# A change to a kernel

A Trainium2 kernel in raw Bass. Each change is traced through the code before it is run; then its result is given, and at the end why.

## The inputs

From the reference program:

~~~python
D_MODEL = 1024
BATCH = 1
SEQ = 256
DEPTH = 2
SSM_WIDTH = D_MODEL // 2
SSM_GROUP = 16
SSM_GROUPS = SSM_WIDTH // SSM_GROUP
SSM_STATE = 64
ATTN_WIDTH = D_MODEL - SSM_WIDTH
ATTN_HEAD_DIM = 64
ATTN_HEADS = ATTN_WIDTH // (2 * ATTN_HEAD_DIM)
IN_COLS = SSM_WIDTH + 3 * ATTN_WIDTH
D_FF = 2752
N_EXPERTS = 8
TOP_K = 2
D_FF_EXPERT = 3584
N_DENSE = (DEPTH + 1) // 2
N_MOE = DEPTH // 2
Q_BLOCK = 128
NORM_EPS = 1e-6
STEP_MIN = 1e-3
STEP_MAX = 1e-1
kernel_name = "hymba_style_s5_diffattn_moe_encoder"
~~~

The reference program's inputs, by name, type and shape:

~~~text
x: float32 [1, 256, 1024]
g_mix: float32 [2, 1024]
w_in: float32 [2, 1024, 2048]
ssm_lambda_re: float32 [2, 2, 32, 64]
ssm_lambda_im: float32 [2, 2, 32, 64]
ssm_log_step: float32 [2, 2, 32]
ssm_b_re: float32 [2, 2, 32, 64, 16]
ssm_b_im: float32 [2, 2, 32, 64, 16]
ssm_c_re: float32 [2, 2, 32, 16, 64]
ssm_c_im: float32 [2, 2, 32, 16, 64]
ssm_d: float32 [2, 512]
w_glu: float32 [2, 512, 512]
b_glu: float32 [2, 512]
g_ssm_out: float32 [2, 512]
lambda_q1: float32 [2, 64]
lambda_k1: float32 [2, 64]
lambda_q2: float32 [2, 64]
lambda_k2: float32 [2, 64]
g_subln: float32 [2, 128]
w_out: float32 [2, 1024, 1024]
g_ffn: float32 [2, 1024]
dense_w_gate: float32 [1, 1024, 2752]
dense_w_up: float32 [1, 1024, 2752]
dense_w_down: float32 [1, 2752, 1024]
w_router: float32 [1, 1024, 8]
b_router: float32 [1, 8]
moe_w_gate: float32 [1, 8, 1024, 3584]
moe_w_up: float32 [1, 8, 1024, 3584]
moe_w_down: float32 [1, 8, 3584, 1024]
g_final: float32 [1024]
~~~

## The kernel

This version passes the check below. Parts that the changes do not touch are left out, as marked.

~~~python
import math
from contextlib import ExitStack
import numpy as np
import concourse.bass as bass
from concourse import mybir
ALU = mybir.AluOpType
ACT = mybir.ActivationFunctionType
F32 = mybir.dt.float32
F32R = mybir.dt.float32r
I32 = mybir.dt.int32
U32 = mybir.dt.uint32
AX = mybir.AxisListType
P = 128
D = 1024
KT = D // P
SEQ = 256
TT = SEQ // P
DEPTH = 2
SW = 512
FT = SW // P
GROUP, STATE = 16, 64
NG = SW // GROUP
GP = NG // 2
ST = GP * 2
PAIRS = GP // 2
NCH = SEQ // 2
HEADS, HD = 4, 64
# ... lines 28 to 32 left out
RING = 6
AHEAD = 4
SKIP = 3
LENT = (2, 5)
PLACE = (0, 1, 4, 2, 3, 5)
CAP = P
EPS = 1e-6
ROUND = 1.5 * 2.0 ** 23
INV2PI = 1.0 / (2.0 * math.pi)
TWOPI = 6.283185
GELU_C = math.sqrt(2.0 / math.pi)
LINIT = [0.8 - 0.6 * math.exp(-0.3 * i) for i in range(DEPTH)]
SLOPES = [2.0 ** (-8.0 * (h + 1) / HEADS) for h in range(HEADS)]
C_ID, C_ONE, C_TRI, C_T, C_E8, C_DIST = 0, 128, 256, 384, 512, 528
# ... lines 47 to 66 stand in the diff
            work += [(f"map{h}.{m}", "A") for m in range(2)]
        elif at == T_TURN:
# ... lines 69 to 82 stand in the diff
    FIRST.setdefault(_s, _i)
RING0, RINGN = 4, 4
SCATTER = (4, 5, 7, 4)
LAST = NE - 1
NOROW = LAST * CAP
FULL = SEQ * 2 // (CAP + 1)
def unit(l, stage, k=0):
    return l * UL + FIRST[stage] + k
def emptied(u):
    who = UNITS[u % UL][1]
    return who, (u // UL) * sum(w == who for _, w in UNITS) + sum(w == who for _, w in UNITS[:u % UL + 1])
def bank(u):
    return RING0 + u % RINGN
def pieces_before(m):
    return 3 * NC_D + 3 * NC_E * m
def encoder(nc, x, consts, rows, params, bmat, cmat, dmat, wmix, wglu, wrouter, wffn, tokens, results, out):
    with ExitStack() as ctx:
# ... lines 100 to 104 left out
        ps = ctx.enter_context(nc.psum_tensor("ps", [P, 8, 512], F32))
        X = sb("X", [P, TT, D])
        hn = sb("hn", [P, TT, D])
        hT = sb("hT", [P, KT, SEQ])
        raw = sb("raw", [P, RING, PIECE])
        cst = sb("cst", [P, C_DIST])
        exact = sb("exact", [P, P + TT * SEQ], F32R)
        par = sb("par", [P, DEPTH, Q_N])
        wr = sb("wr", [P, KT, NE])
# ... lines 114 to 123 left out
        xh = sb("xh", [P, KT, SEQ], F32R)
        xl = sb("xl", [P, KT, SEQ], F32R)
        hidh = sb("hidh", [P, 2, SEQ], F32R)
        hidl = sb("hidl", [P, 2, SEQ], F32R)
        hv = sb("hv", [P, 2, HC])
        pick = sb("pick", [P, 2, TT, CAP])
        wT = sb("wT", [P, SEQ])
        ybuf = sb("ybuf", [P, D])
        scope[0].close()
        scope[0] = ctx
        bw = sb("bw", [P, PAIRS, 2, 2, P])
        cw = sb("cw", [P, 2, ST, 64])
        loc = sb("loc", [P, PAIRS, P])
        phase = sb("phase", [P, 2, SEQ])
        turns = sb("turns", [P, 2, 2, SEQ])
        trig = sb("trig", [P, 3, 3, SEQ])
# ... lines 140 to 144 left out
        uT = sb("uT", [P, FT, SEQ])
        yq = uT
        qk = sb("qk", [P, 2, HEADS, SEQ])
        mixw = sb("mixw", [P, 2, KT, 512])
        cyt = sb("cyt", [P, KT + 2 * FT, SEQ])
        half = [hT[:, 4 * k:4 * k + 4].rearrange("p f t -> p (f t)") for k in range(2)]
        lent = raw[:, PLACE[LENT[0]]:PLACE[LENT[-1]] + 1].rearrange("p b n -> p (b n)")
        def part(at, *shape):
            names = "abcd"[:len(shape)]
            sizes = dict(zip(names, shape))
            flat = lent[:, at * SEQ:at * SEQ + math.prod(shape) * SEQ]
            return flat.rearrange(f"p ({' '.join(names)} t) -> p {' '.join(names)} t", **sizes)
        ri2 = part(0, 2)
# ... lines 158 to 166 stand in the diff
        wg = qk[:].rearrange("p a (f b) t -> p (a f) (b t)", b=2)
        cat, yt, th = cyt[:, 0:KT], cyt[:, KT:KT + FT], cyt[:, KT + FT:KT + 2 * FT]
        bt = cyt[:].rearrange("p (k r) (d m) -> p k r d m", k=PAIRS, d=2)
        bth = cyt[:].rearrange("p (k r) (d a j h) -> p k r d a j h", k=PAIRS, d=2, a=2, j=2)
        ident = cst[:, C_ID:C_ID + P]
        ones = cst[:, C_ONE:C_ONE + P]
        identr, distr = exact[:, 0:P], exact[:, P:P + TT * SEQ]
        names = """in_x0 in_x1 in_cst in_par in_b in_c in_glu in_wr out_done unit_done emptied_act emptied_dve act_chain
            dve_chain sumsq rstd hn_ready small_act small_dve cw_ready phase_ready frac_ready trig_ready bu_ready
            bu_read bu_turned ri_ready scanned summed c_done gin gtanh g_ready gss_done gss_root qs_ready
            score_ready sums_ready diag_ready normed cat_ready hi_done lo_done piece_done xh_done xl_done silu_done
            hv_ready turned hid_hi hid_lo dense_added lg_done routed_exp ex_done picked weighed gathered wt_done
# ... lines 179 to 181 left out
            result_added final_gain""".split()
# ... lines 183 to 186 left out
        def chunk(l, k):
            return 6 * l + k
        def last_use(c):
            return unit(c // 6, "zu", 1) if c % 6 == 0 else unit(c // 6, f"zqkv{2 * (c % 6) - 1}")
        def mix_wait(eng, c):
            eng.wait_ge(mix_full[c % 2], 16 * (c // 2 + 1))
        class Stack:
# ... lines 194 to 202 left out
            def chunk(self, c, g):
                return self.m * NC_E + g * 2 + (self.c0 + c)
# ... lines 205 to 207 left out
            def walk(self, eng, step):
                order = [("A", 0), ("B", 0)]
                for c in range(1, self.n):
                    order += [("A", c), ("B", c), ("D", c - 1)]
                order.append(("D", self.n - 1))
# ... lines 213 to 229 left out
        def _(sp):
# ... lines 231 to 234 left out
            def mix(l, k):
                c = chunk(l, k)
                if k >= 2:
                    sp.wait_ge(s["unit_done"], last_use(c - 2) + 1)
                sp.dma_start(mixw[:, c % 2], wmix[l, k]).then_inc(mix_full[c % 2], 16)
            def glu(l):
                sp.wait_ge(s["unit_done"], unit(l, f"map{HEADS - 1}.1") + 1)
                sp.dma_start(wg, wglu[l]).then_inc(s["in_glu"], 16)
            def spread_u(l):
                sp.wait_ge(s["u_zero"], l + 1)
                sp.wait_ge(s["emptied_act"], emptied(unit(l, "zu", 1))[1])
# ... lines 246 to 255 left out
            def gather_y(l, ft):
# ... lines 257 to 260 left out
                for b in range(2):
                    for a in range(2):
                        for j in range(2):
                            at, to = 64 * a + 32 * j, 32 * (2 * b + a)
                            sp.dma_start(yq[to:to + 32, ft, j * NCH:(j + 1) * NCH],
                                         th[at:at + 32, ft, b * NCH:(b + 1) * NCH]).then_inc(s["in_yq_last" if ft == FT - 1 else "in_yq"], 16)
            def mixer(l, ahead, returned):
                mix(l, 0)
                sp.dma_start(cyt[:], bmat[l]).then_inc(s["in_b"], 16)
# ... lines 270 to 273 left out
                sp.dma_start(loc[:], dmat[l]).then_inc(s["in_d"], 16)
# ... lines 275 to 282 left out
                glu(l)
# ... lines 284 to 294 left out
            first = [((q + SKIP) % RING, q) for q in range(RING)]
            mixer(0, [f for f in first if f[0] not in LENT], [f for f in first if f[0] in LENT])
# ... lines 297 to 306 left out
            sp.dma_start(results[NOROW:NOROW + 1], rows[0:1, 2 * D:3 * D]).then_inc(s["y_out"], 16)
# ... lines 308 to 329 left out
        def _(pool):
            pool.dma_start(identr, consts[:, C_ID:C_ID + P]).then_inc(s["in_exact"], 16)
            pool.dma_start(distr, consts[:, C_DIST:C_DIST + TT * SEQ]).then_inc(s["in_exact"], 16)
            for l in range(DEPTH):
                for i in range(GP):
# ... lines 335 to 339 left out
                    nc.gpsimd.tensor_tensor(ro[:, b, 0], st[:, n % 3], trig[:, n % 3, 0:1, :].to_broadcast([P, 2, SEQ]),
# ... lines 341 to 347 left out
            pool.dma_start(ybuf[:], rows[:, 0:D]).then_inc(s["gain_in"], 16)
# ... lines 349 to 366 left out
            pool.dma_start(half[0], rows[:, D:2 * D]).then_inc(s["final_gain"], 16)
        @block.scalar
        def _(act):
            chain = [0]
            def link(ins):
                chain[0] += 1
                ins.then_inc(s["act_chain"], 1)
                act.wait_ge(s["act_chain"], chain[0])
# ... lines 375 to 378 left out
            def norm_roots(m, tokens_ready):
                act.wait_ge(s["dve_chain"], 1)
                nc.scalar.activation(col[:, 89:90], col[:, 17:18], ACT.Sqrt)
                for t in range(TT):
# ... lines 383 to 385 left out
                    nc.scalar.activation(col[:, 8 + t:9 + t], col[:, 4 + t:5 + t], ACT.Sqrt).then_inc(s["small_act"], 1)
# ... lines 387 to 391 left out
            def ffn_roots(l):
                act.wait_ge(s["frstd"], l + 1)
                nc.scalar.activation(col[:, 8:10], col[:, 4:6], ACT.Sqrt).then_inc(s["small_act"], 1)
            def norm_empty(l, stage, gain):
                for k in (1, 3):
                    full(unit(l, stage, k))
                    for j in range(2):
                        f = 2 * k + j
                        ins = nc.scalar.activation(hT[:, f, :], ps[:, bank(unit(l, stage, k)), j * 256:j * 256 + 256],
                                                   ACT.Copy, scale=par[:, l, gain + f:gain + f + 1])
                    ins.then_inc(s["emptied_act"], 1)
            def phases(l, i):
# ... lines 404 to 407 left out
                for d in range(2):
                    turn = small[:, 4, 2 * i + d:2 * i + d + 1]
                    c = slice(d * NCH, (d + 1) * NCH)
                    nc.scalar.activation(phase[:, 0, c], cst[:, C_T:C_T + NCH], ACT.Copy, scale=turn)
# ... lines 412 to 415 left out
            def nearest(l, i):
# ... lines 417 to 419 left out
                nc.scalar.activation(turns[:, i % 2], phase[:], ACT.Copy, bias=ROUND).then_inc(s["phase_ready"], 1)
# ... lines 421 to 434 left out
            def attention(l, h, at):
                if at == T_EXP:
                    if h >= 2:
                        full(unit(l, f"turn{h - 2}"))
                    for m in range(2):
                        act.wait_ge(s["score_ready"], 2 * (HEADS * l + h) + m + 1)
                        pb = ps[:, bank(unit(l, f"map{h}.{m}"))]
                        for q in range(TT):
                            c = 4 * (h % 2) + 2 * m + q
                            ins = nc.scalar.activation(S[:, h % 2, m, q], pb[:, q * SEQ:(q + 1) * SEQ], ACT.Exp,
                                                       bias=col[:, 64 + c:65 + c], scale=-SLOPES[h],
                                                       accum_out=col[:, 72 + c:73 + c])
                        ins.then_inc(s["emptied_act"], 1)
                elif at == T_DIAG:
                    act.wait_ge(s["sums_ready"], HEADS * l + h + 1)
                    if h:
                        full(unit(l, f"turn{h - 1}"))
                    for m in range(2):
                        for q in range(TT):
                            c = 80 + 4 * (h % 2) + 2 * m + q
                            ins = nc.scalar.activation(diag[:, m, q], ident, ACT.Copy, scale=col[:, c:c + 1])
                    ins.then_inc(s["diag_ready"], 1)
                elif at == T_TURN:
                    u = unit(l, f"turn{h}")
                    full(u)
                    nc.scalar.activation(AT, ps[:, bank(u)].rearrange("p (k t) -> p k t", k=TT),
                                         ACT.Copy).then_inc(s["emptied_act"], 1)
                elif at == T_OUT:
# ... lines 463 to 469 stand in the diff
                act.wait_ge(raw_full[slot], stack.loads(j, g))
                at_least(act, "piece_done", q - (RING - 1))
                nc.scalar.activation(wh[slot], raw[:, PLACE[slot]], ACT.Copy).then_inc(s["hi_done"], 1)
            def stream(stack, nt, more, hooks=None, middle=None):
                w = nt * P
                def hidden_upper(c, g):
                    act.wait_ge(s["turned"], stack.chunk(c, g) + 1)
                    nc.scalar.activation(hidh[:, :, 0:w], ps[:, 6, 0:2 * w].rearrange("p (a t) -> p a t", a=2),
                                         ACT.Copy).then_inc(s["hid_hi"], 1)
                def step(j, g, kind, c):
                    if j == 3 * stack.n - 1:
# ... lines 481 to 485 left out
                    if kind == "A" and c:
                        hidden_upper(c - 1, g)
                    if kind == "B":
                        k = stack.chunk(c, g)
# ... lines 490 to 502 left out
            for l in range(DEPTH):
# ... lines 504 to 519 left out
                for k in range(2):
                    u = unit(l, "zu", k)
                    full(u)
                    nc.scalar.activation(uT[:, 2 * k:2 * k + 2, :], ps[:, bank(u)].rearrange("p (a t) -> p a t", a=2),
                                         ACT.Copy).then_inc(s["emptied_act"], 1)
                for k in range(PAIRS):
                    u = unit(l, "bt", k)
                    full(u)
                    nc.scalar.activation(bw[:, k], ps[:, bank(u)].rearrange("p (r d m) -> p r d m", r=2, d=2),
                                         ACT.Copy).then_inc(s["emptied_act"], 1)
                phases(l, 1)
                trigs(l, 0, lambda: nearest(l, 1))
                for i in range(STEPS):
                    if i + 2 < GP:
                        phases(l, i + 2)
                        trigs(l, i + 1, lambda: nearest(l, i + 2))
# ... lines 536 to 549 stand in the diff
                            else:
# ... lines 551 to 562 stand in the diff
                            if i == HEAD_AT[h] + at:
                                attention(l, h, at)
                    if i % 4 == 1 and 1 < i < GP + 2:
                        gelu_tanh(l, i // 4 - 1)
                stack = Stack(None if l == 0 else 0)
                act.wait_ge(s["c_done"], GP * (l + 1))
                upper(stack, 0, 0)
                upper(stack, 1, 0)
                for k in range(2):
                    u = unit(l, "glu", k)
                    full(u)
                    for j in range(2):
                        f = 2 * k + j
                        ins = nc.scalar.activation(th[:, f], ps[:, bank(u), j * 256:j * 256 + 256], ACT.Tanh,
                                                   bias=col[:, 20 + f:21 + f], scale=0.25)
                    ins.then_inc(s["emptied_act"], 1)
                act.wait_ge(s["gss_done"], l + 1)
                nc.scalar.activation(col[:, 32:34], ps[:, 2, 0:TT], ACT.Sqrt, bias=col[:, 19:20],
                                     scale=1.0 / SW).then_inc(s["gss_root"], 1)
                ffn_squares(l)
                if l == 0:
                    for k in range(4):
                        u = unit(l, "fnorm", k)
                        full(u)
                        for j in range(2):
                            f = 2 * k + j
                            ins = nc.scalar.activation(xh[:, f], ps[:, bank(u), j * 256:j * 256 + 256], ACT.Copy,
# ... lines 590 to 592 left out
                    nc.scalar.activation(col[:, 90:91], col[:, 17:18], ACT.Copy).then_inc(s["emptied_act"], 2)
                else:
                    norm_empty(l, "fnorm", Q_GFFN)
# ... lines 596 to 602 left out
            def gather(m):
                act.wait_ge(s["gathered"], m + 1)
                nc.scalar.activation(xh[:, :, 0:CAP], ps[:, 4:6].rearrange("p b (a t) -> p (b a) t", a=4),
                                     ACT.Copy).then_inc(s["xh_done"], 1)
            def evict(p):
# ... lines 608 to 610 left out
                nc.scalar.activation(ybuf[:, 0:512], ps[:, 2], ACT.Copy, scale=gates[:, one(p)]).then_inc(s["acc_act"], 1)
# ... lines 612 to 616 left out
            def expert(m, prev, more):
                stack = Stack(m)
                def middle():
                    if more:
                        gather(m + 1)
                    else:
                        act.wait_ge(s["wt_done"], m - LAST + 1)
                        nc.scalar.activation(wT[:], ps[:, 7, 0:SEQ], ACT.Copy).then_inc(s["wt_ready"], 1)
                hooks = {0: lambda: evict(m - 1), 1: lambda: ship(m - 1)} if prev else None
                stream(stack, 1, more, hooks, middle)
                if not more:
                    act.wait_ge(s["piece_done"], stack.piece(3 * NC_E, 0))
                    act.wait_ge(s["y_out"], 16 * NE)
                    nc.scalar.activation(ybuf[:, 0:512], ps[:, 2], ACT.Copy).then_inc(s["acc_act"], 1)
# ... lines 631 to 650 left out
        def _(dve):
            chain = [0]
            def link(ins):
                chain[0] += 1
                ins.then_inc(s["dve_chain"], 1)
                dve.wait_ge(s["dve_chain"], chain[0])
# ... lines 657 to 666 left out
            def norm_scale(m, done="hn_ready", gain=None):
                for t in range(TT):
                    dve.wait_ge(s["sumsq"], TT * m + t + 1)
                    ts(col[:, 4 + t:5 + t], col[:, 2 * t:2 * t + 1], 1.0 / D, EPS, ALU.mult, ALU.add).then_inc(s["rstd"], 1)
                    small_act()
                    link(nc.vector.reciprocal(col[:, 6 + t:7 + t], col[:, 8 + t:9 + t]))
# ... lines 673 to 679 left out
            def ffn_scale(l):
                dve.wait_ge(s["fsumsq"], l + 1)
                ts(col[:, 4:6], col[:, 0:4:2], 1.0 / D, EPS, ALU.mult, ALU.add).then_inc(s["frstd"], 1)
                small_act()
                nc.vector.reciprocal(col[:, 6:8], col[:, 8:10]).then_inc(s["scale_ready"], 1)
                dve.wait_ge(s["scale_ready"], l + 1)
            def norm_empty(l, stage, gain):
                for k in (0, 2):
                    u = unit(l, stage, k)
                    full(u)
                    for j in range(2):
                        f = 2 * k + j
                        ins = ts(hT[:, f, :], ps[:, bank(u), j * 256:j * 256 + 256],
# ... lines 693 to 697 left out
            def scalars(l):
# ... lines 699 to 732 left out
                nc.vector.reciprocal(sm[:, 11], sm[:, 11])
# ... lines 734 to 779 left out
            def local(l):
                dve.wait_ge(s["in_d"], 16 * (l + 1))
                for d in range(2):
                    u = unit(l, f"loc{d}")
                    full(u)
                    for a in range(2):
                        at, to = 64 * a + 32 * d, 64 * a + 32 * (1 - d)
                        blk = loc[at:at + 32, :, to:to + 32]
                        got = ps[at:at + 32, bank(u)].rearrange("p (k a n) -> p k a n", a=2, n=32)[:, :, a, :]
# ... lines 789 to 795 left out
            def gelu_in(l, ft):
                dve.wait_ge(s["c_done"], GP * l + 4 * (ft + 1))
                y = ps[:, 2 + ft % 2, 0:SEQ]
# ... lines 799 to 802 left out
            def gelu_out(l, ft):
                dve.wait_ge(s["gtanh"], FT * l + ft + 1)
                stt(th[:, ft], th[:, ft], 1.0, ps[:, 2 + ft % 2, 0:SEQ], ALU.add, ALU.mult).then_inc(s["g_ready"], 1)
            def rotate_in(l, i):
# ... lines 807 to 815 left out
                tt(bu, bu, trig[:, n % 3, 0:1, :].to_broadcast([P, 2, SEQ]), ALU.mult).then_inc(s["bu_turned"], 1)
# ... lines 817 to 821 left out
            def scan(l, i):
# ... lines 823 to 826 left out
                for d in range(2):
                    decay = small[:, 16, 2 * i + d:2 * i + d + 1].to_broadcast([P, NCH])
                    for r in range(2):
                        c = r * SEQ + d * NCH
# ... lines 831 to 833 left out
            def score(l, h, m):
                u = unit(l, f"map{h}.{m}")
                full(u)
                c, least = 64 + 4 * (h % 2) + 2 * m, col[:, 34 + 2 * m:36 + 2 * m]
                at_least(dve, "score_ready", 2 * (HEADS * l + h) + m - 1)
                link(nc.vector.tensor_reduce(least, ps[:, bank(u)].rearrange("p (a t) -> p a t", a=TT), axis=AX.X, op=ALU.min))
                ts(col[:, c:c + 2], least, SLOPES[h], None, ALU.mult).then_inc(s["score_ready"], 1)
            def sums(l, h):
                c = 4 * (h % 2)
                dve.wait_ge(s["emptied_act"], emptied(unit(l, f"map{h}.1"))[1])
                link(nc.vector.reciprocal(col[:, 80 + c:84 + c], col[:, 72 + c:76 + c]))
                ts(col[:, 82 + c:84 + c], col[:, 82 + c:84 + c], col[:, 14:15], None, ALU.mult).then_inc(s["sums_ready"], 1)
# ... lines 846 to 853 stand in the diff
                    full(u)
                    if b:
                        dve.wait_ge(s["emptied_dve"], emptied(unit(l, f"atn{b - 1}.{k}"))[1])
                    xs = X[:, k // 2, (k % 2) * 512:(k % 2) * 512 + 512]
                    tt(xs, xs, ps[:, bank(u)], ALU.add).then_inc(s["emptied_dve"], 1)
            def lower(stack, j, g):
                dve.wait_ge(s["hi_done"], stack.piece(j, g) + 1)
                slot = stack.slot(j)
                tt(wl[slot], raw[:, PLACE[slot]], wh[slot].bitcast(F32), ALU.subtract).then_inc(s["lo_done"], 1)
            def stream(stack, nt, more, hooks=None, middle=None):
                w = nt * P
                def hidden_lower(c, g):
                    dve.wait_ge(s["hid_hi"], stack.chunk(c, g) + 1)
                    tt(hidl[:, :, 0:w], ps[:, 6, 0:2 * w].rearrange("p (a t) -> p a t", a=2),
                       hidh[:, :, 0:w].bitcast(F32), ALU.subtract).then_inc(s["hid_lo"], 1)
                def step(j, g, kind, c):
# ... lines 870 to 875 left out
                    if kind == "A" and c:
                        hidden_lower(c - 1, g)
                    if kind == "B":
                        k = stack.chunk(c, g)
# ... lines 880 to 889 left out
            for l in range(DEPTH):
# ... lines 891 to 902 left out
                for i in range(STEPS):
                    for h in range(HEADS):
                        if i == HEAD_AT[h] + T_SUMS:
# ... lines 906 to 914 left out
                    for h in range(HEADS):
                        if i == HEAD_AT[h] + 1:
                            score(l, h, 0)
                            score(l, h, 1)
                    for b in range(HEADS // 2):
                        if i == OMS_AT[b] + 1:
# ... lines 921 to 930 left out
                for k in range(2):
                    dve.wait_ge(s["emptied_act"], emptied(unit(l, "glu", k))[1])
# ... lines 933 to 941 left out
                link(nc.vector.reciprocal(col[:, 92:94], col[:, 32:34]))
                for k in range(4):
# ... lines 944 to 947 left out
                    stt(xs, ps[:, bank(u)], col[:, 92 + t:93 + t], xs, ALU.mult, ALU.add).then_inc(s["emptied_dve"], 1)
                if l:
                    nc.vector.memset(col[:, 61:62], 0.0).then_inc(s["mixer_done"], 1)
                    norm_empty(l, "fnorm", Q_GFFN)
                else:
                    for k in range(4):
                        u = unit(l, "fnorm", k)
                        dve.wait_ge(s["xh_part"], k + 1)
                        for j in range(2):
                            f = 2 * k + j
                            ins = stt(xl[:, f], ps[:, bank(u), j * 256:j * 256 + 256],
# ... lines 959 to 1002 left out
            link(nc.vector.reciprocal(col[:, 54:56], col[:, 42:44]))
# ... lines 1004 to 1033 left out
            def row_lists():
                at = rt[:, 6]
                link(ts(tmp, e8, -1.0, None, ALU.is_lt))
                link(ts(lg, at, float(CAP), None, ALU.is_lt))
                link(tt(tmp, tmp, lg, ALU.mult))
                link(stt(lg, e8, float(CAP), at, ALU.mult, ALU.add))
                link(ts(lg, lg, float(CAP), None, ALU.add))
                link(tt(tmp, tmp, lg, ALU.mult))
                for k, chosen in enumerate((oh0, oh1)):
# ... lines 1043 to 1080 left out
            def evict(p):
                dve.wait_ge(s["piece_done"], Stack(p).piece(3 * NC_E, 0))
                dve.wait_ge(s["y_out"], 16 * (p + 1))
                ts(ybuf[:, 512:D], ps[:, 3], gates[:, one(p)], None, ALU.mult).then_inc(s["acc_dve"], 1)
            def expert(m, e, part, prev, more):
# ... lines 1086 to 1092 left out
                def later():
# ... lines 1094 to 1098 left out
                    elif part == 0:
# ... lines 1100 to 1107 left out
                if not more:
                    dve.wait_ge(s["piece_done"], stack.piece(3 * NC_E, 0))
                    dve.wait_ge(s["y_out"], 16 * NE)
                    nc.vector.tensor_copy(ybuf[:, 512:D], ps[:, 3]).then_inc(s["acc_dve"], 1)
# ... lines 1112 to 1139 left out
        def _(pe):
            mm = nc.tensor.matmul
            def free(u):
                if u >= RINGN:
                    who, n = emptied(u - RINGN)
                    pe.wait_ge(s["emptied_act" if who == "A" else "emptied_dve"], n)
            def empty_wait(u):
                who, n = emptied(u)
                pe.wait_ge(s["emptied_act" if who == "A" else "emptied_dve"], n)
# ... lines 1149 to 1152 left out
            def turn_tokens(l, stage, rows, t):
                for k in range(4):
                    u = unit(l, stage, k)
                    if t == 0:
                        free(u)
                    for j in range(2):
                        f = 2 * k + j
                        ins = nc.tensor.transpose(ps[:, bank(u), j * 256 + t * P:j * 256 + (t + 1) * P],
# ... lines 1161 to 1163 left out
            def ht_ready(l, stage):
                empty_wait(unit(l, stage, 2))
                empty_wait(unit(l, stage, 3))
            def project(l, u, c, k):
                free(u)
                for j in range(2):
                    n = 2 * k + j
                    for f in range(KT):
                        ins = mm(ps[:, bank(u), j * 256:j * 256 + 256], mixw[:, c % 2, f, n * P:(n + 1) * P],
                                 hT[:, f, :], start=(f == 0), stop=(f == KT - 1))
                ins.then_inc(s["unit_done"], 1)
                return ins
            def turn_b(l):
                pe.wait_ge(s["lamb_ready"], l + 1)
                for k in range(PAIRS):
                    u = unit(l, "bt", k)
                    free(u)
                    for r in range(2):
                        for d in range(2):
                            at = (2 * r + d) * P
                            ins = nc.tensor.transpose(ps[:, bank(u), at:at + P], bt[:, k, r, d], ident)
                    ins.then_inc(s["unit_done"], 1)
            def bu(l, i):
# ... lines 1187 to 1190 left out
                for d in range(2):
                    u = ush[q:q + 64, k, NCH:0:-1] if d else ush[q:q + 64, k, 0:NCH]
                    for r in range(2):
                        c = r * SEQ + d * NCH
                        ins = mm(ps[:, i % 2, c:c + NCH], bw[q:q + 64, k, r, d, :], u, start=True, stop=True,
                                 tile_position=(q, 0))
                ins.then_inc(s["bu_ready"], 1)
            def local(l, d):
                u = unit(l, f"loc{d}")
                free(u)
                c = cw[:].rearrange("p r (k a d) (j n) -> p r k a d j n", a=2, d=2, j=2)
                for k in range(PAIRS):
                    for r in range(2):
                        ins = mm(ps[:, bank(u), k * 64:k * 64 + 64], bt[:, k, r, d], c[:, r, k, :, d, d, :],
                                 start=(r == 0), stop=(r == 1))
                ins.then_inc(s["unit_done"], 1)
            def outputs(l, i):
# ... lines 1208 to 1212 left out
                if i % 2 == 0:
                    mm(ps[:, 2 + ft % 2, c:c + NCH], loc[:, k, :], usw[:, k, :], start=True, stop=False)
                pe.wait_ge(s["summed"], n + 1)
                for d in range(2):
                    for r in range(2):
                        a = ro[:, i % 2, 0, r, d * NCH:(d + 1) * NCH]
                        if d:
                            a = a[:, ::-1]
                        ins = mm(ps[q:q + 64, 2 + ft % 2, c:c + NCH], cw[:, r, 2 * i + d, :], a, start=False,
                                 stop=(d == 1 and r == 1), tile_position=(0, q))
                ins.then_inc(s["c_done"], 1)
            def attention(l, stage):
                u, h = unit(l, stage), int(stage.split(".")[0][-1])
                free(u)
# ... lines 1227 to 1234 stand in the diff
                        mm(to, identr, distr[:, q * SEQ:(q + 1) * SEQ], start=(q == 0), stop=False)
                        ins = mm(to, qT[r, h, q * P:(q + 1) * P], kT[r, h, :], start=False, stop=(q == TT - 1))
                elif stage[:4] == "turn":
                    pe.wait_ge(s["diag_ready"], HEADS * l + h + 1)
                    for kt in range(TT):
                        for q in range(TT):
                            at = kt * 256 + q * P
                            for m in range(2):
# ... lines 1243 to 1256 stand in the diff
                    if h == 0 and k < 2:
                        mix_wait(pe, c)
                    pe.wait_ge(s["normed"], HEADS // 2 * l + h + 1)
                    for a in range(2):
                        f = FT + 2 * h + a
                        ins = mm(ps[:, bank(u), :], cat[:, f, t * P:(t + 1) * P], mixw[:, c % 2, f, :],
                                 start=(a == 0), stop=(a == 1))
                ins.then_inc(s["unit_done"], 1)
            def glu(l, k, fs):
                u = unit(l, "glu", k)
                if fs[0] == 0:
                    free(u)
                for f in fs:
                    for j in range(2):
                        n = 2 * k + j
                        ins = mm(ps[:, bank(u), j * 256:j * 256 + 256], wg[:, f, n * P:(n + 1) * P], yq[:, f],
                                 start=(f == 0 and j == 0), stop=(f == FT - 1 and j == 1))
                if fs[-1] == FT - 1:
                    ins.then_inc(s["unit_done"], 1)
            def output(l, k, fs):
                u = unit(l, "out", k)
                c, t = chunk(l, 4 + k % 2), k // 2
                if fs[0] == 0:
                    free(u)
                for f in fs:
                    ins = mm(ps[:, bank(u), :], cat[:, f, t * P:(t + 1) * P], mixw[:, c % 2, f, :],
# ... lines 1283 to 1300 stand in the diff
                def turn(c, g):
                    pe.wait_ge(s["hv_ready"], stack.chunk(c, g) + 1)
                    for a in range(2):
                        for t in range(nt):
                            ins = nc.tensor.transpose(ps[:, 6, (a * nt + t) * P:(a * nt + t + 1) * P],
                                                      hv[:, t, a * P:(a + 1) * P], ident)
                    ins.then_inc(s["turned"], 1)
                def step(j, g, kind, c):
                    q, slot, k = stack.piece(j, g), stack.slot(j), stack.chunk(c, g)
                    if j == 3 * stack.n - 1:
                        turn(c, g)
# ... lines 1312 to 1314 left out
                    if kind == "D":
                        pe.wait_ge(s["hid_lo"], k + 1)
                        first, last = j == 4 and isinstance(g, int) and g == 0, j == 3 * stack.n - 1
                        order = [(a, t) for a in range(2) for t in range(nt)]
                        if last and nt == TT:
                            order = [(a, t) for t in range(nt) for a in range(2)]
                        for a, t in order:
                            for i, (x2, w2) in enumerate(((hidh, wh), (hidl, wh), (hidh, wl))):
                                for n in range(2):
                                    at = a * D + n * 512
                                    ins = mm(ps[:, 2 + 2 * t + n], x2[:, a, t * P:(t + 1) * P],
                                             w2[slot][:, at:at + 512], start=first and a == 0 and i == 0, stop=last and a == 1 and i == 2)
                            if last and nt == TT and (a, t) == (1, 0):
                                ins.then_inc(s["dense_half"], 1)
                        ins.then_inc(s["piece_done"], 1)
                        if first and after_d0:
                            after_d0()
                        return
                    if kind == "A":
                        at_least(pe, "hv_ready", k if nt == TT else k - 1)
                    for t in range(nt):
                        b = t if nt == TT else c % 2
                        for f in range(4):
# ... lines 1338 to 1340 left out
                            for i, (x2, w2) in enumerate(halves):
                                ins = mm(ps[:, b], x2[:, fx, t * P:(t + 1) * P], w2[slot][:, f * 512:(f + 1) * 512],
                                         start=(fx == 0 and i == 0), stop=(fx == KT - 1 and i == 2))
                    ins.then_inc(s["piece_done"], 1)
                    if kind == "A" and c:
                        turn(c - 1, g)
                stack.walk(pe, step)
            for l in range(DEPTH):
                if l == 0:
                    pe.wait_ge(s["in_id"], 16)
                norm(l)
                ht_ready(l, "norm")
                mix_wait(pe, chunk(l, 0))
                for k in range(2):
                    project(l, unit(l, "zu", k), chunk(l, 0), k)
                turn_b(l)
                for i in range(STEPS):
                    if 0 < i < GP - 1:
# ... lines 1359 to 1365 stand in the diff
                                bu(l, 0)
                                bu(l, 1)
                        elif stage[:3] == "loc":
                            pe.wait_ge(s["cw_ready"], l + 1)
                            local(l, int(stage[3:]))
                        else:
                            attention(l, stage)
                    if i == LOCAL_AT + 1:
                        empty_wait(unit(l, "loc1"))
                        pe.wait_ge(s["in_usw"], 128 * (l + 1))
                    if 0 < i <= GP:
# ... lines 1377 to 1379 left out
                glu(l, 0, range(FT - 1))
                glu(l, 1, range(FT - 1))
                pe.wait_ge(s["in_yq_last"], 128 * (l + 1))
                for k in range(2):
                    glu(l, k, range(FT - 1, FT))
# ... lines 1385 to 1388 left out
                for t in range(TT):
                    for f in range(FT):
                        ins = mm(ps[:, 2, t:t + 1], th[:, f, t * P:(t + 1) * P], ones[:, 0:1], start=(f == 0),
# ... lines 1392 to 1395 left out
                for t in range(TT):
                    empty_wait(unit(l, "out", 2 * t + 1))
                    turn_tokens(l, "fnorm", X, t)
                if l == 0:
                    stream(Stack(None), TT)
                else:
                    ht_ready(l, "fnorm")
            pe.wait_ge(s["in_wr"], 16)
            for t in range(TT):
                for f in range(KT):
                    ins = mm(ps[:, 4, t * NE:(t + 1) * NE], hT[:, f, t * P:(t + 1) * P], wr[:, f, :],
                             start=(f == 0), stop=(f == KT - 1))
# ... lines 1408 to 1410 left out
            mm(ps[:, 5, 0:NE], tri, rt[:, 4, 0], start=True, stop=True)
            mm(ps[:, 5, NE:2 * NE], ones, rt[:, 4, 0], start=True, stop=False)
            mm(ps[:, 5, NE:2 * NE], tri, rt[:, 4, 1], start=False, stop=True)
            mm(ps[:, 5, 2 * NE:3 * NE], ones, rt[:, 4, 0], start=True, stop=False)
            mm(ps[:, 5, 2 * NE:3 * NE], ones, rt[:, 4, 1], start=False, stop=True).then_inc(s["pos_done"], 1)
            def gather_rows(m):
                pe.wait_ge(s["in_rows"], 16 * m)
                for f in range(KT):
# ... lines 1419 to 1421 left out
            def meta(m):
                pe.wait_ge(s["picked"], m + 1)
                pe.wait_ge(s["tg_ready"], 1)
                for t in range(TT):
                    ins = mm(ps[:, 7, 0:2], pick[:, 0, t], tg[:, t, m, :] if isinstance(m, int) else tg[:, t, one(m), :],
                             start=(t == 0), stop=(t == TT - 1))
                ins.then_inc(s["meta_done"], 1)
            def gather(m):
                pe.wait_ge(s["picked"], m + 1)
                for f in range(KT):
                    for t in range(TT):
                        ins = mm(ps[:, 4 + f // 4, (f % 4) * P:(f % 4 + 1) * P], hn[:, t, f * P:(f + 1) * P],
                                 pick[:, 0, t], start=(t == 0), stop=(t == TT - 1))
                ins.then_inc(s["gathered"], 1)
            def scatter(m):
# ... lines 1437 to 1439 left out
                for k in range(2 * TT):
# ... lines 1441 to 1443 left out
                    mm(ps[:, SCATTER[k]], wT[:, t * P:(t + 1) * P], ybuf[:, n * 512:(n + 1) * 512],
# ... lines 1445 to 1476 left out
def constants():
    c = np.zeros((P, C_N), np.float32)
    p = np.arange(P)
    key = np.concatenate([2 * p, 2 * p + 1])
    c[:, C_ID:C_ID + P] = np.eye(P)
    c[:, C_ONE:C_ONE + P] = 1.0
    c[:, C_TRI:C_TRI + P] = p[:, None] < p[None, :]
    for q in range(TT):
        c[:, C_DIST + q * SEQ:C_DIST + (q + 1) * SEQ] = np.abs(2 * p[:, None] + q - key[None, :])
    c[:, C_T:C_T + P] = p
    c[:, C_E8:C_E8 + 16] = np.tile(np.arange(NE) - NE, 2)
    return c
def kernel(**inputs):
    import concourse.bacc as bacc
    from concourse.bass_utils import run_bass_kernel_spmd
    a = {k: np.asarray(v) for k, v in inputs.items()}
    f32 = np.float32
    def by_feature(g, n):
        return g.reshape(DEPTH, n, P).transpose(0, 2, 1)
    def by_state(g):
        return g.reshape(DEPTH, 2, GP, 2, STATE).transpose(0, 3, 4, 2, 1).reshape(DEPTH, P, ST)
    def on_all(r):
        return np.broadcast_to(r[:, None, :], (r.shape[0], P, r.shape[1]))
    step = np.broadcast_to(a["ssm_log_step"][..., None], a["ssm_lambda_re"].shape)
    par = np.concatenate([
        by_feature(a["g_mix"], KT), by_feature(a["g_ffn"], KT), by_feature(a["ssm_d"], FT),
        by_feature(a["b_glu"], FT), by_feature(a["g_ssm_out"], FT), by_feature(a["g_subln"], 1),
        by_state(a["ssm_lambda_re"]), by_state(a["ssm_lambda_im"]), by_state(step),
        on_all(np.concatenate([a["lambda_q1"], a["lambda_k1"], a["lambda_q2"], a["lambda_k2"]], 1)),
        on_all(np.broadcast_to(a["b_router"], (DEPTH, NE)))], 2)
    rows = on_all(np.concatenate([a["g_ffn"][1], a["g_final"], np.zeros(D, f32)])[None])[0]
    bmat = np.zeros((DEPTH, 2, STATE, PAIRS, 2, 2, 2, 2, 2, GROUP), f32)
    cmat = np.zeros((DEPTH, 2, STATE, 2, PAIRS, 2, 2, 2, 2, GROUP), f32)
    for r, (b, c) in enumerate((("ssm_b_re", "ssm_c_re"), ("ssm_b_im", "ssm_c_im"))):
        b7 = a[b].reshape(DEPTH, 2, PAIRS, 2, 2, STATE, GROUP)
        c7 = a[c].reshape(DEPTH, 2, PAIRS, 2, 2, GROUP, STATE)
        for g in range(2):
            for j in range(2):
                bmat[:, g, :, :, r, :, :, j, g, :] = b7[:, :, :, :, g].transpose(0, 4, 2, 1, 3, 5)
                cmat[:, g, :, r, :, :, :, j, g, :] = c7[:, :, :, :, g].transpose(0, 5, 2, 3, 1, 4)
    bmat = bmat.reshape(DEPTH, P, KT + 2 * FT, SEQ)
    cmat = cmat.reshape(DEPTH, P, 2, ST, 64)
    dmat = np.zeros((DEPTH, 2, 2, 32, PAIRS, 2, 2, 32), f32)
    d4 = a["ssm_d"].reshape(DEPTH, PAIRS, 2, 32)
    for g in range(2):
        for j in range(2):
            for n in range(32):
                dmat[:, g, j, n, :, g, 1 - j, n] = d4[:, :, g, n]
# ... lines 1525 to 1531 stand in the diff
        n, _, dff = gate.shape
        pad = ((0, 0), (0, 0), (0, nch * HC - dff))
        gu = np.stack([np.pad(w, pad).reshape(n, 2, 4, P, nch, HC) for w in (gate, up)])
        gu = gu.transpose(1, 5, 2, 4, 3, 0, 6).reshape(n, nch, 2, P, PIECE)
        dn = np.pad(down, ((0, 0), pad[2], (0, 0))).reshape(n, nch, 2, P, D).transpose(0, 1, 3, 2, 4)
        dn = dn.reshape(n, nch, P, PIECE)
        out = [gu[:, 0, 0], gu[:, 0, 1]]
        for c in range(1, nch):
            out += [gu[:, c, 0], gu[:, c, 1], dn[:, c - 1]]
        out.append(dn[:, nch - 1])
        return np.stack(out, 1).reshape(n * 3 * nch, P, PIECE)
    wffn = np.concatenate([
        ffn(a["dense_w_gate"], a["dense_w_up"], a["dense_w_down"], NC_D),
        ffn(a["moe_w_gate"][0], a["moe_w_up"][0], a["moe_w_down"][0], NC_E)])
    arrays = {
        "x_in": a["x"][0].reshape(P, TT, D),
        "consts": constants(), "rows": rows, "params": par.transpose(1, 0, 2), "bmat": bmat, "cmat": cmat, "dmat": dmat,
        "wmix": wmix, "wglu": wglu, "wrouter": wrouter, "wffn": wffn,
    }
    arrays = {k: np.ascontiguousarray(v, dtype=f32) for k, v in arrays.items()}
    nc = bacc.Bacc("TRN2", target_bir_lowering=False, num_devices=1)
    aps = [nc.dram_tensor(k, v.shape, F32, kind="ExternalInput").ap() for k, v in arrays.items()]
    tokens = nc.dram_tensor("tokens", (SEQ, D), F32).ap()
    results = nc.dram_tensor("results", (NOROW + 1, D), F32).ap()
    out = nc.dram_tensor("y_out", (P, TT, D), F32, kind="ExternalOutput").ap()
    encoder(nc, *aps, tokens, results, out)
    got = run_bass_kernel_spmd(nc, [arrays], core_ids=[0]).results[0]["y_out"]
    return np.ascontiguousarray(got).reshape(1, SEQ, D)
~~~

## The check

Each version is built for the chip and then run in the instruction-level simulator with its race detector on. The run must end, and the outputs must be finite and agree with the reference within bounds. A version can fail by a data race, a semaphore race, a deadlock, NaN or inf, wrong values, a read of memory that it has not written, or a refusal by the build. The simulator fills memory that was never written with NaN and refuses most reads of bytes that still belong to an earlier tile.

## Change 1, to the kernel above

~~~diff
--- before.py
+++ after.py
@@ -47,20 +47,20 @@
 C_N = 1040
 Q_GMIX, Q_GFFN, Q_D, Q_BGLU, Q_GSSM, Q_GSUB, Q_LRE, Q_LIM, Q_LS, Q_LQ, Q_BR = 0, 8, 16, 20, 24, 28, 29, 61, 93, 125, 381
 Q_N = Q_BR + NE
-ZQKV_AT = (0, 1, 3, 4, 6, 8)
+ZQKV_AT = ((0, 0), (0, 0), (1, 2), (3, 4), (5, 6), (7, 7))
 LOCAL_AT = 0
-HEAD_AT = [6, 8, 10, 12]
+HEAD_AT = [3, 5, 9, 11]
 T_EXP, T_SUMS, T_DIAG, T_TURN, T_OUT = 1, 2, 3, 4, 5
 OMS_AT = [HEAD_AT[2 * b + 1] + T_OUT + 1 for b in range(HEADS // 2)]
 ATN_AT = [OMS_AT[0] + 2, OMS_AT[1] + 1]
 STEPS = max(GP + 3, ATN_AT[-1] + 3)
 def beside(i):
+    if i == 0:
+        return [("zqkv0", "A"), ("loc0", "D"), ("zqkv1/0", ""), ("loc1", "D"), ("zqkv1/1", "A")]
     work = []
-    for k, at in enumerate(ZQKV_AT):
-        if at == i:
-            work.append((f"zqkv{k}", "A"))
-            if k == 0:
-                work += [(f"loc{d}", "D") for d in range(2)]
+    for b in range(HEADS // 2):
+        if i == OMS_AT[b]:
+            work.append((f"oms{b}", "A"))
     for h in range(HEADS):
         at = i - HEAD_AT[h]
         if at == 0:
@@ -69,14 +69,19 @@
             work.append((f"turn{h}", "A"))
         elif at == T_OUT:
             work.append((f"head{h}", "A"))
+    for k, (first, last) in enumerate(ZQKV_AT):
+        if i == first == last:
+            work.append((f"zqkv{k}", "A"))
+        elif i == first:
+            work.append((f"zqkv{k}/0", ""))
+        elif i == last:
+            work.append((f"zqkv{k}/1", "A"))
     for b in range(HEADS // 2):
-        if i == OMS_AT[b]:
-            work.append((f"oms{b}", "A"))
         if 0 <= i - ATN_AT[b] < 2:
             work += [(f"atn{b}.{2 * (i - ATN_AT[b]) + k}", "D") for k in range(2)]
     return work
 UNITS = ([("norm", "D"), ("norm", "A")] * 2 + [("zu", "A")] * 2 + [("bt", "A")] * PAIRS
-         + [w for i in range(STEPS) for w in beside(i)] + [("glu", "A")] * 2 + [("out", "D")] * 4 + [("fnorm", "D"), ("fnorm", "A")] * 2)
+         + [(n.split("/")[0], who) for i in range(STEPS) for n, who in beside(i) if who] + [("glu", "A")] * 2 + [("out", "D")] * 4 + [("fnorm", "D"), ("fnorm", "A")] * 2)
 UL = len(UNITS)
 FIRST = {}
 for _i, (_s, _) in enumerate(UNITS):
@@ -158,9 +163,9 @@
         st = part(2, 3, 2)
         ro = part(8, 2, 2, 2)
         S = hn[:].rearrange("p h (m q t) -> p h m q t", m=2, q=TT)
-        AT = hT[:, 0:2]
-        diag = hT[:, 2:4].rearrange("p m (q t) -> p m q t", q=TT)
-        osq = hT[:, 4:8].rearrange("p (k a) t -> p k a t", k=2)
+        diag = bw[:, 0].rearrange("p r d m -> p (r d m)").rearrange("p (m q t) -> p m q t", m=2, q=TT)
+        AT = bw[:, 1].rearrange("p r d m -> p (r d m)").rearrange("p (k t) -> p k t", k=TT)
+        osq = cyt[:, 0:2]
         ctmp = lent.rearrange("p (r i n) -> p r i n", r=2, n=32)
         btmp = lent[:, 0:8 * SEQ].rearrange("p (r d k a h) -> p r d k a h", r=2, d=2, k=PAIRS, a=2)
         qT, kT = qk[:, 0], qk[:, 1]
@@ -463,7 +468,7 @@
                     u = unit(l, f"head{h}")
                     full(u)
                     nc.scalar.activation(cat[:, FT + h], ps[:, bank(u), 0:SEQ], ACT.Copy, scale=col[:, 15:16])
-                    nc.scalar.activation(osq[:, h // 2, h % 2], ps[:, bank(u), 0:SEQ],
+                    nc.scalar.activation(osq[:, h % 2], ps[:, bank(u), 0:SEQ],
                                          ACT.Square).then_inc(s["emptied_act"], 1)
             def upper(stack, j, g):
                 q, slot = stack.piece(j, g), stack.slot(j)
@@ -536,14 +541,14 @@
                     elif i + 1 < GP:
                         trigs(l, i + 1)
                     for k in range(6):
-                        if ZQKV_AT[k] != i - 1:
+                        if ZQKV_AT[k][1] != i - 1:
                             continue
                         u = unit(l, f"zqkv{k}")
                         full(u)
                         pb = ps[:, bank(u)]
-                        if k < 4:
-                            h = 2 * (k % 2)
-                            if k < 2:
+                        if k // 2 != 1:
+                            h = k // 4 * 2
+                            if k % 2 == 0:
                                 for a in range(2):
                                     ins = nc.scalar.activation(qT[:, h + a], pb[:, a * SEQ:(a + 1) * SEQ], ACT.Copy,
                                                                scale=-HD ** -0.5 / SLOPES[h + a])
@@ -551,12 +556,12 @@
                                 ins = nc.scalar.activation(kT[:, h:h + 2, :], pb.rearrange("p (a t) -> p a t", a=2), ACT.Copy)
                             ins.then_inc(s["emptied_act"], 1)
                         else:
-                            nc.scalar.activation(v[:, k - 4], pb, ACT.Copy).then_inc(s["emptied_act"], 1)
+                            nc.scalar.activation(v[:, k - 2], pb, ACT.Copy).then_inc(s["emptied_act"], 1)
                     if i - 1 in OMS_AT:
                         b = OMS_AT.index(i - 1)
                         u = unit(l, f"oms{b}")
                         full(u)
-                        nc.scalar.activation(osq[:, b], ps[:, bank(u)].rearrange("p (a t) -> p a t", a=2), ACT.Sqrt,
+                        nc.scalar.activation(osq, ps[:, bank(u)].rearrange("p (a t) -> p a t", a=2), ACT.Sqrt,
                                              bias=col[:, 18:19], scale=1.0 / (2 * HD)).then_inc(s["emptied_act"], 1)
                     for at in (T_EXP, T_DIAG, T_TURN, T_OUT):
                         for h in range(HEADS):
@@ -846,8 +851,8 @@
             def head_norm(l, b):
                 dve.wait_ge(s["emptied_act"], emptied(unit(l, f"oms{b}"))[1])
                 heads = cat[:, FT + 2 * b:FT + 2 * b + 2]
-                link(nc.vector.reciprocal(osq[:, b], osq[:, b]))
-                tt(heads, heads, osq[:, b], ALU.mult).then_inc(s["normed"], 1)
+                link(nc.vector.reciprocal(osq, osq))
+                tt(heads, heads, osq, ALU.mult).then_inc(s["normed"], 1)
             def attention_out(l, b, at):
                 for k in range(2 * at, 2 * at + 2):
                     u = unit(l, f"atn{b}.{k}")
@@ -1227,8 +1232,10 @@
                 if stage[:3] == "map":
                     m = int(stage[-1])
                     if h == 0:
-                        empty_wait(unit(l, "zqkv3"))
+                        empty_wait(unit(l, "zqkv1"))
                         pe.wait_ge(s["in_exact"], 32)
+                    elif h == 2:
+                        empty_wait(unit(l, "zqkv5"))
                     r = slice(HD * m, HD * m + HD)
                     for q in range(TT):
                         to = ps[:, bank(u), q * 256:q * 256 + 256]
@@ -1243,14 +1250,14 @@
                                 ins = mm(ps[:, bank(u), at:at + P], S[:, h % 2, m, q, kt * P:(kt + 1) * P], diag[:, m, q],
                                          start=(m == 0), stop=(m == 1))
                 elif stage[:4] == "head":
-                    empty_wait(unit(l, "zqkv5"))
+                    empty_wait(unit(l, "zqkv3"))
                     empty_wait(unit(l, f"turn{h}"))
                     for kt in range(TT):
                         ins = mm(ps[:, bank(u), 0:SEQ], v[:, kt, h * P:(h + 1) * P], AT[:, kt],
                                  start=(kt == 0), stop=(kt == TT - 1))
                 elif stage[:3] == "oms":
                     empty_wait(unit(l, f"head{2 * h + 1}"))
-                    ins = mm(ps[:, bank(u)], ones, osq[:, h], start=True, stop=True)
+                    ins = mm(ps[:, bank(u)], ones, osq, start=True, stop=True)
                 else:
                     k = int(stage[-1])
                     c, t = chunk(l, 4 + k % 2), k // 2
@@ -1283,18 +1290,24 @@
                              start=(f == 0), stop=(f == FT - 1))
                 if fs[-1] == FT - 1:
                     ins.then_inc(s["unit_done"], 1)
-            def zqkv(l, k):
-                u = unit(l, f"zqkv{k}")
-                if k % 2 == 0:
-                    mix_wait(pe, chunk(l, 1 + k // 2))
-                if k < 4:
-                    project(l, u, chunk(l, 1 + k // 2), k % 2)
-                else:
+            def zqkv(l, name):
+                k, parts = int(name[4]), (0, 1) if "/" not in name else (int(name[-1]),)
+                u, c = unit(l, f"zqkv{k}"), chunk(l, 1 + k // 2)
+                if 0 in parts:
+                    if k % 2 == 0:
+                        mix_wait(pe, c)
                     free(u)
-                    t = k - 4
+                for j in parts:
                     for f in range(KT):
-                        ins = mm(ps[:, bank(u), :], hT[:, f, t * P:(t + 1) * P], mixw[:, chunk(l, 3) % 2, f, :],
-                                 start=(f == 0), stop=(f == KT - 1))
+                        if k // 2 != 1:
+                            n = 2 * (k % 2) + j
+                            ins = mm(ps[:, bank(u), j * 256:j * 256 + 256], mixw[:, c % 2, f, n * P:(n + 1) * P], hT[:, f, :],
+                                     start=(f == 0), stop=(f == KT - 1))
+                        elif f // (KT // 2) == j:
+                            t = k - 2
+                            ins = mm(ps[:, bank(u), :], hT[:, f, t * P:(t + 1) * P], mixw[:, c % 2, f, :],
+                                     start=(f == 0), stop=(f == KT - 1))
+                if 1 in parts:
                     ins.then_inc(s["unit_done"], 1)
             def stream(stack, nt, after_d0=None, middle=None):
                 halves = ((xh, wh), (xl, wh), (xh, wl))
@@ -1359,7 +1372,7 @@
                         bu(l, i + 1)
                     for stage, _ in beside(i):
                         if stage[:4] == "zqkv":
-                            zqkv(l, int(stage[4:]))
+                            zqkv(l, stage)
                             if stage == "zqkv0":
                                 empty_wait(unit(l, "bt", PAIRS - 1))
                                 pe.wait_ge(s["in_ush"], 128 * (l + 1))
@@ -1525,7 +1538,8 @@
     dmat = dmat.reshape(DEPTH, P, PAIRS, P)
     def chunks(w, kt, n):
         return w.reshape(DEPTH, kt, P, n, 512).transpose(0, 3, 2, 1, 4)
-    wmix = np.concatenate([chunks(a["w_in"], KT, 4), chunks(a["w_out"], KT, 2)], 1)
+    cols = np.arange(4 * SW).reshape(8, SW // 2)[[0, 1, 2, 4, 6, 7, 3, 5]].reshape(-1)
+    wmix = np.concatenate([chunks(a["w_in"][:, :, cols], KT, 4), chunks(a["w_out"], KT, 2)], 1)
     wglu = chunks(a["w_glu"], FT, 1)[:, 0]
     wrouter = a["w_router"][0].reshape(KT, P, NE).transpose(1, 0, 2)
     def ffn(gate, up, down, nch):
~~~

### Trace

1. Inventory, in diff order.
   - `ZQKV_AT` becomes (first, last) pairs and `HEAD_AT` becomes [3, 5, 9, 11]. `beside` and `UNITS` are reordered, with "/0" half entries that count no unit.
   - `diag` and `AT` move from `hT` to `bw[:, 0]` and `bw[:, 1]`. `osq` becomes a single buffer, `cyt[:, 0:2]`.
   - The ACT head Square, the zqkv copies (q, k and v indices) and the oms Sqrt change. DVE `head_norm` changes.
   - PE waits move: map0 waits for zqkv1, map2 for zqkv5, head for zqkv3. The oms operand changes.
   - PE `zqkv` takes a name and can run in halves. The columns of `wmix` are permuted.

2. Schedule constants. `OMS_AT` = [5+5+1, 11+5+1] = [11, 17], `ATN_AT` = [13, 18], `STEPS` = max(19, 21) = 21. Unit numbers per layer:
   - norm 0-3, zu 4-5, bt 6-13, zqkv0 14, loc0 15, loc1 16, zqkv1 17, zqkv2 18
   - map0 19-20, zqkv3 21, map1 22-23, zqkv4 24, turn0 25, zqkv5 26, head0 27, turn1 28
   - map2 29-30, head1 31, oms0 32, map3 33-34, turn2 35, atn0.0-1 36-37, head2 38, atn0.2-3 39-40
   - turn3 41, head3 42, oms1 43, atn1 44-47, glu 48-49, out 50-53, fnorm 54-57

   `UL` is 58, as before, since no unit is lost.

3. Does `unit_done` still count in unit order? In step 0 PE issues zqkv0, loc0, half of zqkv1, loc1, then the other half. Only `if 1 in parts: ins.then_inc(...)` increments, so the order is 14, 15, 16, 17. Zqkv2 (steps 1, 2), zqkv3 (3, 4) and zqkv4 (5, 6) have no other unit completing between their halves. The count holds.

4. Does ACT empty in the order `emptied` assumes? Its loop at step i does zqkv with last == i-1, then oms of i-1, then EXP, DIAG, TURN, OUT.
   - Step 1: 14, 17. Step 3: 18. Step 4: 19-20. Step 5: 21. Step 6: 22-23.
   - Step 7: zqkv4 24, then turn0 25. Step 8: zqkv5 26, then head0 27. Step 9: 28.
   - Step 10: map2 29-30, then head1 31. Step 12: oms0 32, then map3 33-34.
   - Steps 13-16: 35, 38, 41, 42. Step 18: 43.

   This is strictly ascending. Putting oms ahead of maps in `beside` matches step 12.

5. Ring banks. `free(u)` for zqkv1 (17) runs before loc1 is issued. It needs unit 13, bt7, emptied by ACT before its loop. In layer 0 the banks are zqkv1 5, loc1 4, loc0 7, zqkv0 6. The open half sits in a bank nothing else writes. Accumulation is safe too: for q/k each `j` has its own start, and the earlier column group is finished. For v the start is f=0 in part 0 and the stop f=7 in part 1. By the Trainium skill's PSUM page, a `first_mm` clears bits only in its own bank, so matmuls in banks 0-3 between halves do not disturb it.

6. Deadlock by ring or data?
   - PE step 5 map1.1 (23) needs map0.0, emptied at ACT step 4 after DVE scores at step 4.
   - PE 7: turn0 needs unit 21 and DIAG at ACT 6; zqkv5 needs unit 22 at ACT 6.
   - PE 9: map2.0 needs 25, and both maps need zqkv5 (ACT 8). PE 11: map3 needs 29 and 30 at ACT 10.
   - PE 13: atn0.0 needs oms0 (ACT 12) and `normed`, from `head_norm` at DVE step `OMS_AT`+1 = 12.
   - PE 14: atn0.3 (40) needs atn0.0, emptied by DVE. The call site is not shown. `bu(l, 15)` is issued at the start of PE step 14, so the scan work DVE may pass through is already fed.
   - PE 17: oms1 (43) needs unit 39 and head3.

   No cycle is visible.

7. Weight chunks. `cols` orders 256-wide blocks 0, 1 | 2, 4 | 6, 7 | 3, 5, which is u | q01, k01 | v | q23, k23. PE takes chunk 1+k//2, so zqkv0 is q of heads 0 and 1, zqkv1 their k, zqkv2-3 v with t=k-2, and zqkv4-5 q and k of heads 2 and 3. ACT uses `h = k // 4 * 2`, k%2==0 for `qT`, and `v[:, k - 2]`. All agree. `last_use` names zqkv1, 3, 5 for chunks 1, 2, 3, still the last readers. `glu` overwrites `qk` only after map3.1 (34), later than every `qk` write.

8. Readiness of operands. Map0 and map1 need only heads 0 and 1: zqkv1's count also covers zqkv0. Map2 waits for zqkv5, which covers zqkv4, and map3 follows on the same queue. Head waits for zqkv3, so both `v` halves are present.

9. `bw` reuse. Each pair holds 2·2·128 = 512 floats; `diag` is 2·2·128 and `AT` 2·256, so both fit. `bw[:, 0]` feeds bu 0 and 1, `bw[:, 1]` bu 2 and 3, the last issued at PE step 2. DIAG of head 0 at ACT 6 waits on `sums_ready`, and ACT has already passed the `score_ready` wait for map0.1, issued at PE 3. The tensor engine page of the Trainium skill says MATMULs complete in program order, so those reads are over.
   - Could `diag` be overwritten early? `if h: full(turn{h-1})` closes it.
   - Could `AT`? Turn1 (28) is issued after head0 (27), and `full(turn1)` precedes the write; the later heads repeat it.
   - Early `upper` writes may land in the same storage. ACT has by then passed full(oms1), beyond turn3 and head3. Layer 1's `bw` copies also wait on bt units.

10. `osq` at `cyt[:, 0:2]`, single. It covers bt pair 0, whose readers are `turn_b` and `local`, finished before unit 17. The first write is at ACT 8 behind full(head0). The other double-use question: head2's Square at ACT 14 against `head_norm(0)` reading `osq`. ACT waits for unit 38. PE issues 36 first, after `pe.wait_ge(s["normed"], ...)`, which the final `tt` of `head_norm(0)` increments. That chain closes it. The SSM half of `cat` is produced after `dve.wait_ge(... "glu" ...)`, later than oms1; its writing lines are left out.

11. Earlier `S` writes into `hn` (ACT 4) come after PE's norm transposes. The exp sums in column 72+c are reused by head 2 only after full(turn0), which required `diag_ready` and hence sums(0). Score columns for head 2 wait for map2, whose `free` needs turn0, after EXP of head 0. The definition of `v` is left out.

12. Operand form. `osq` stays [P, 2, 256] into a 512-column output, within one bank. The `bw` views are contiguous F32 in SBUF, as the `hT` views were.

13. Weighing. No printed line gives a fault. The riskiest new access is the single `osq`, closed by atn0.0's wait on `normed` ahead of head2. The remaining risk is in unseen SP and DVE call sites. The forecast is that the version passes.

Verdict before the run: it passes the check (chance of passing: 88 in 100).

### Result

The version passed the check. It also gave the right result on a Trainium2 chip.

## Why change 1 passed

A near version failed with a data race:

~~~text
PsumBankConflict: PSUM bank conflict (core 0): Activation READ(ps) and the earlier PE WRITE(ps) both use PSUM bank 4, partitions 0-31, and nothing orders them: the earlier instruction is PE instruction #145 and engine Activation is only synchronized with PE instructions through #144.
Prior Instruction I-4427 :  PE Matmult out=[dt.float32@ps_set+2304:[[4096, 128], [1, 256]]] in=[dt.float32@hT_set:[[2048, 128], [1, 256]], dt.float32@mixw_set+4480:[[8192, 128], [1, 128]]] start_tensor_calc=True stop_tensor_calc=False tile_size=(128, 128) tile_position=(0, 0) 
[cut]
~~~

From that version to this one:

~~~diff
--- before.py
+++ after.py
@@ -57,5 +57,5 @@
 def beside(i):
     if i == 0:
-        return [("zqkv0", "A"), ("loc0", "D"), ("zqkv1/0", "A"), ("loc1", "D"), ("zqkv1/1", "")]
+        return [("zqkv0", "A"), ("loc0", "D"), ("zqkv1/0", ""), ("loc1", "D"), ("zqkv1/1", "A")]
     work = []
     for b in range(HEADS // 2):
@@ -74,7 +74,7 @@
             work.append((f"zqkv{k}", "A"))
         elif i == first:
-            work.append((f"zqkv{k}/0", "A"))
+            work.append((f"zqkv{k}/0", ""))
         elif i == last:
-            work.append((f"zqkv{k}/1", ""))
+            work.append((f"zqkv{k}/1", "A"))
     for b in range(HEADS // 2):
         if 0 <= i - ATN_AT[b] < 2:
~~~

The order in `UNITS` gives each unit its bank and the count that `full` waits for, so it must match the order in which PE increments `unit_done`. A split projection increments only under `if 1 in parts:`. Step 0 is the one place where another unit, loc1, completes between two halves. Counting `("zqkv1/1", "A")` and leaving `("zqkv1/0", "")` out of `UNITS` makes loc1 unit 16 in bank 4 and zqkv1 unit 17 in bank 5, in the order of the increments. This rule comes from the code.

The near version counted the first half. That made zqkv1 unit 16 in bank 4 and loc1 unit 17, while PE still incremented for loc1 first. That increment met ACT's wait for zqkv1, so its copy could read bank 4 while the second half was being written.

The message fits. The output at 2304 is 4·512 + 256, the `j` = 1 half of bank 4, and the `mixw` offset 4480 is 4096 + 3·128, so buffer 1 and n = 3. In layer 0 that is zqkv1. The two changed entries inside the loop alter no number, since no unit completes between the halves of zqkv2, zqkv3 or zqkv4. The Trainium skill's PSUM page says such a collision is a hardware error with wrong reads; the near version on a chip was not run.

The trace in hindsight. The forecast was right. Step 3 decided it: it set the issue order of step 0 against the only increment, `if 1 in parts: ins.then_inc(...)`, and got 14, 15, 16, 17. Step 5 then placed the open half in bank 5, apart from loc1 in bank 4. Step 6 left the DVE call site of `attention_out` open, step 10 the lines that write the SSM half of `cat`, and step 11 the definition of `v`. Step 9's remark on early `upper` writes was a guess about storage. The pass shows no race or hang from these in the simulator, and the chip run gave the right result.

To carry over. When a unit of work is split into halves and one shared counter is read by position in a list, check that the list names the unit at the half that increments, wherever another unit completes in between.
